# A change to a kernel

A Trainium2 kernel in raw Bass. Each change is traced through the code before it is run; then its result is given, and at the end why.

## The inputs

From the reference program:

~~~python
D_MODEL = 2048
BATCH = 1
SEQ = 512
DEPTH = 1
ATTN_HEAD_DIM = 128
ATTN_WIDTH = D_MODEL // 2
N_ATTN_HEADS = ATTN_WIDTH // ATTN_HEAD_DIM
POOL_WIDTH = D_MODEL // 4
POOL_WINDOWS = (2, 4, 8, 16)
POOL_GROUP = POOL_WIDTH // len(POOL_WINDOWS)
LRU_WIDTH = D_MODEL // 4
N_LRU_BLOCKS = 4
LRU_BLOCK = LRU_WIDTH // N_LRU_BLOCKS
LRU_C = 8.0
CONV_WIDTH = 4
N_IDX_HEADS = 16
IDX_DIM = 64
TOPK_MAX = 256
QUERY_BLOCK = 128
N_BUCKETS = 32
MAX_DISTANCE = 128
MLP_HIDDEN = 4 * D_MODEL
NORM_EPS = 1e-6
COLUMN_SIZES = (ATTN_WIDTH, ATTN_WIDTH, ATTN_WIDTH, N_IDX_HEADS * IDX_DIM, IDX_DIM,
                N_IDX_HEADS, POOL_WIDTH, LRU_WIDTH, LRU_WIDTH)
IN_WIDTH = 3 * ATTN_WIDTH + N_IDX_HEADS * IDX_DIM + IDX_DIM + N_IDX_HEADS + POOL_WIDTH + 2 * LRU_WIDTH
kernel_name = 'hybrid_dsa_pool_rglru_block'
~~~

The reference program's inputs, by name, type and shape:

~~~text
x: float32 [1, 512, 2048]
c: float32 [1, 2048]
positions: int32 [1, 512]
rel_bias: float32 [32, 8]
w_mod: float32 [1, 2048, 12288]
b_mod: float32 [1, 12288]
g_pre_mix: float32 [1, 2048]
g_post_mix: float32 [1, 2048]
g_pre_mlp: float32 [1, 2048]
g_post_mlp: float32 [1, 2048]
w_in: float32 [1, 2048, 5712]
pool_w: float32 [1, 4, 128, 128]
pool_scale: float32 [1, 512]
conv_w: float32 [1, 4, 512]
conv_b: float32 [1, 512]
gate_r_w: float32 [1, 4, 128, 128]
gate_r_b: float32 [1, 512]
gate_i_w: float32 [1, 4, 128, 128]
gate_i_b: float32 [1, 512]
lru_lambda: float32 [1, 512]
g_attn_out: float32 [1, 1024]
g_pool_out: float32 [1, 512]
g_lru_out: float32 [1, 512]
w_out: float32 [1, 2048, 2048]
w_mlp_up: float32 [1, 2048, 8192]
w_mlp_down: float32 [1, 8192, 2048]
~~~

## The kernel

This version passes the check below. Parts that the changes do not touch are left out, as marked.

~~~python
from contextlib import ExitStack
import numpy as np
import concourse.bass as bass
from concourse import mybir
F32 = mybir.dt.float32
F32R = mybir.dt.float32r
BF16 = mybir.dt.bfloat16
I32 = mybir.dt.int32
ALU = mybir.AluOpType
ACT = mybir.ActivationFunctionType
AXX = mybir.AxisListType.X
P = 128
D = 2048
T = 512
KD = D // P
TT = T // P
HEADS, HD = 8, 128
AW = HEADS * HD
IH, ID = 16, 64
# ... lines 20 to 27 left out
NEG = -1e30
TAKEN = -3e38
C_Q, C_K, C_V, C_QI = 0, AW, 2 * AW, 3 * AW
C_KI = C_QI + IH * ID
C_WI = C_KI + ID
C_POOL = C_WI + IH
# ... lines 34 to 38 left out
SG = KD // KS
G_KW, G_QI, G_LRU, G_GATE, G_POOL, G_K, G_Q, G_V = 0, 1, 3, 4, 5, 6, 8, 10
# ... lines 41 to 44 left out
CHUNK = 1024
STEPS = HIDDEN // CHUNK
HT = CHUNK // P
UPG, DNG = CHUNK // 512, D // 512
DS = HT // KS
STEP_SLABS = UPG * SG + DNG * DS
SHIFT1, SCALE1, GATE1, SHIFT2, SCALE2, GATE2 = range(6)
MOD_ORDER = [SCALE1, SHIFT1, GATE1, SCALE2, SHIFT2, GATE2]
# ... lines 53 to 72 stand in the diff
    + [("out0", "AD"), ("out1", "AD"), ("out2", "AD"), ("mod5", "D"), ("out3", "AD")]
)
STAGE = {name: n for n, (name, _) in enumerate(STAGES)}
TURN_HALF = (len(STAGES) + 1) % 2
GROUP_OF = {"s0": 1, "s1": 1} | {f"g{g}": g for g in range(2, PROJ_GROUPS)} | {f"out{d}": PROJ_GROUPS + d for d in range(TT)}
CONV_DONE, U_ARG, SCANNED, GELU_ARG, LRU_DONE, POOL_DIFF, SQ_SUMMED = range(1, 8)
BRANCH_SQ = 10
KW = ID + IH
# ... lines 81 to 83 left out
assert BIAS_FIRST + BIAS_BLOCK * MOD_BLOCKS == N_BIAS
TOPK_AT = 56
PROB_SLOTS, BM_SLOTS = 4, 8
S_BANK, SQ_BANK = 4 * (STAGE["out0"] % 2), 4 * ((STAGE["out0"] + 1) % 2)
O_BANK = SQ_BANK + 1
PT_BANK = (S_BANK + 3, SQ_BANK + 3)
LAG_EXP, LAG_NORM, LAG_TURN, LAG_HI, LAG_LO, LAG_PV = 0, 1, 3, 2, 3, 5
TILE_ORDER = ((0,), (1,), (2,), (3,))
EARLY_SPLITS = RING + (KD - 4) // KS + 1
# ... lines 93 to 101 stand in the diff
    return k % 4 == 3
def steps_by_pool(k):
    return sum(pool_makes(n) for n in range(k))
def bucket_starts():
    exact = NBUCKET // 2
    return [b if b < exact else int(np.ceil(exact * (MAXDIST / exact) ** ((b - exact) / (NBUCKET - exact)) - 1e-9))
            for b in range(NBUCKET)]
def columns():
# ... lines 110 to 119 left out
def build(nc, x, x_turned, columns_in, positions, pos_columns, rel_bias, w_mod_first, w_mod, w_in, w_key,
# ... lines 121 to 130 left out
    with ExitStack() as ctx:
        def sb(name, shape, dt):
            return ctx.enter_context(nc.sbuf_tensor(name, shape, dt))
        def sem(name):
            return ctx.enter_context(nc.semaphore(name))
# ... lines 136 to 138 left out
        ident = sb("ident", [P, P], F32)
# ... lines 140 to 146 left out
        pos_k = sb("pos_k", [P, T], F32)
        pos_q = sb("pos_q", [P, TT], F32)
# ... lines 149 to 156 left out
        w_idx = sb("w_idx", [P, TT, IH], F32)
# ... lines 158 to 167 left out
        def at(kb, name, shape, dt):
            with ExitStack() as e:
                if kb:
                    e.enter_context(nc.sbuf_tensor(f"below_{name}", [P, int(kb * 256)], F32))
                return e.enter_context(nc.sbuf_tensor(name, shape, dt))
# ... lines 173 to 191 left out
        score = at(4, "score", [P, TT, T], F32)
        qi_hi = at(84, "qi_hi", [P, IH // 2, T], F32R)
        qi_lo = at(100, "qi_lo", [P, IH // 2, T], F32R)
        ki_hi = [at(116, "ki_hi0", [P, T], F32R), at(0, "ki_hi1", [P, T], F32R)]
        ki_lo = [at(118, "ki_lo0", [P, T], F32R), at(2, "ki_lo1", [P, T], F32R)]
        relu = at(120, "relu", [P, 2, T], F32)
        widx_t = at(148, "widx_t", [P, T], F32)
# ... lines 199 to 238 left out
        def mod_slot(g):
            n = g - MOD_EARLY
# ... lines 241 to 253 left out
        psum = ctx.enter_context(nc.psum_tensor("psum", [P, 8, 512], F32))
        def bank(stage, b):
            return psum[:, 4 * (stage % 2) + b, :]
        raw_landed = [sem(f"raw_landed{i}") for i in range(RING)]
        hi_ready, lo_pool, lo_dve, slab_used = sem("hi_ready"), sem("lo_pool"), sem("lo_dve"), sem("slab_used")
        stage_done, act_freed, dve_freed = sem("stage_done"), sem("act_freed"), sem("dve_freed")
        dve_chain, act_chain, pool_chain = sem("dve_chain"), sem("act_chain"), sem("pool_chain")
        ident_ready, cols_in, pos_in, x_landed = sem("ident_ready"), sem("cols_in"), sem("pos_in"), [sem(f"x_landed{t}") for t in range(TT)]
        mod_landed, mod_step = [sem(f"mod_landed{i}") for i in range(2)], sem("mod_step")
        ring_landed, ring_used = [sem(f"ring_landed{i}") for i in range(4)], sem("ring_used")
        rows_copied, cols_done = sem("rows_copied"), sem("cols_done")
        c_ready, start_done, xsq_ready, xsum_done, xn_ready = sem("c_ready"), sem("start_done"), sem("xsq_ready"), sem("xsum_done"), sem("xn_ready")
        bias_done, bias_copied, key_copied = sem("bias_done"), sem("bias_copied"), sem("key_copied")
        start_ready = sem("start_ready")
        consts, rb_in, blk_ready, reach_ready = sem("consts"), sem("rb_in"), sem("blk_ready"), sem("reach_ready")
        step_dve, step_pool, step_used = sem("step_dve"), sem("step_pool"), sem("step_used")
        bias_stored = [sem(f"bias_stored{i}") for i in range(2)]
        vec_ready, c_tanh, diag_ready = sem("vec_ready"), sem("c_tanh"), sem("diag_ready")
        root_ready, rinv_ready = sem("root_ready"), sem("rinv_ready")
        mul_ready, h_hi_ready, h_ready = sem("mul_ready"), sem("h_hi_ready"), sem("h_ready")
        turned, turned_used = sem("turned"), sem("turned_used")
# ... lines 275 to 280 stand in the diff
        mask_done, gate_col, gate_stored, g_landed = sem("mask_done"), sem("gate_col"), sem("gate_stored"), sem("g_landed")
        bias_landed = [sem(f"bias_landed{i}") for i in range(BM_SLOTS)]
        bm_ready = sem("bm_ready")
        qk_hi, q_lo_ready, k_lo_ready = sem("qk_hi"), sem("q_lo_ready"), sem("k_lo_ready")
        s_done, max_ready, exp_ready, probs_ready, pt_done, pt_hi_ready, pt_lo_ready = (
            sem("s_done"), sem("max_ready"), sem("exp_ready"), sem("probs_ready"), sem("pt_done"),
            sem("pt_hi_ready"), sem("pt_lo_ready"))
        pv_done, o_ready, sq_ready, sq_used = sem("pv_done"), sem("o_ready"), sem("sq_ready"), sem("sq_used")
        mixed_full, mixed_hi, mixed_ready = sem("mixed_full"), sem("mixed_hi"), sem("mixed_ready")
        x_again, x1_ready, x1_stored = [sem(f"x_again{t}") for t in range(TT)], sem("x1_ready"), [sem(f"x1_stored{t}") for t in range(TT)]
        y2_zero, y2_done, y2_squared = sem("y2_zero"), sem("y2_done"), sem("y2_squared")
        up_relu, up_used, u2_ready = sem("up_relu"), sem("up_used"), sem("u2_ready")
        x1_back, final_ready, out_stored = sem("x1_back"), sem("final_ready"), sem("out_stored")
        class Chain:
            def __init__(self, eng, counter):
                self.eng, self.counter, self.n = eng, counter, 0
            def put(self, instruction):
                instruction.then_inc(self.counter, 1)
                self.n += 1
                return self.n
            def wait(self, n=None):
                self.eng.wait_ge(self.counter, self.n if n is None else n)
            def link(self, instruction):
                self.put(instruction)
                self.wait()
        def slab_source(s):
            g, j = divmod(s, SG)
            if s < 2 * SG:
                j, g = divmod(s, 2)
            k = slice(KS * j, KS * j + KS)
            if g == G_KW:
                return w_key[:, k, :], KW
            if g < PROJ_GROUPS:
                col = {G_QI: C_QI, G_QI + 1: C_QI + 512, G_LRU: C_LRU, G_GATE: C_GATE, G_POOL: C_POOL, G_K: C_K,
# ... lines 315 to 324 left out
        def wait_stage(eng, name):
            if name in GROUP_OF:
                eng.wait_ge(slab_used, SG * (GROUP_OF[name] + 1))
            else:
                counted = [k for k, _ in STAGES if k not in GROUP_OF]
                eng.wait_ge(stage_done, counted.index(name) + 1)
# ... lines 331 to 344 left out
        def _(sp):
# ... lines 346 to 350 left out
            def load_mod(g):
                j, k = divmod(g, KD)
                dst, slot, _ = mod_slot(g)
                if g >= MOD_EARLY + 2:
                    sp.wait_ge(mod_step, g - MOD_EARLY - 1)
                else:
                    sp.wait_ge(ring_used, MOD_EARLY)
                m = MOD_ORDER[j] - 2
                sp.dma_start(dst, w_mod_d[:, k, D * m:D * (m + 1)]).then_inc(mod_landed[slot], 16)
            def load_ring(g):
                b, q = divmod(g, 4)
# ... lines 362 to 365 left out
            for t in range(TT):
                sp.dma_start(x_t[:, 4 * t:4 * t + 4, :], x_turned[:, 4 * t:4 * t + 4, :]).then_inc(x_landed[t], 16)
            for b in range(MOD_BLOCKS):
                for q in range(4):
                    load_ring(4 * b + q)
                load_slab(2 * b)
                load_slab(2 * b + 1)
            for s in range(2 * SG - 2, PROJ_SLABS):
                for g in mods_beside(s):
                    load_mod(g)
                load_slab(s + 2)
                if s == 2 * SG + 2:
# ... lines 378 to 386 stand in the diff
                        sp.dma_start(gates_w[:, k, :, :], w.rearrange("a g c d -> c (a g) d")).then_inc(gates_in, 16)
                if s == 44:
                    sp.wait_ge(gate_col, 1)
                    store_gate(sp, 0)
                if s == 50:
                    sp.dma_start(pool_ws[:], pool_w.rearrange("a g c d -> c (a g) d")).then_inc(pool_in, 16)
            load_slab(PROJ_SLABS + 2)
# ... lines 394 to 399 left out
            for s in range(PROJ_SLABS, MLP0):
# ... lines 401 to 410 left out
                if SG <= k < SG + KD:
                    load_mod(5 * KD + k - SG)
# ... lines 413 to 415 left out
                if k == SG + KD + 1:
                    sp.wait_ge(mod_step, 6 * KD - MOD_EARLY)
                    sp.dma_start(x_in[2][:], x_d[:, 2, :]).then_inc(x_again[2], 16)
            def load_mlp(s, i, local):
                wait_count = MLP0 - PROJ_SLABS - RING + 1 + local
                sp.wait_ge(lo_dve, i * STEP_SLABS + wait_count)
                if local < UPG * SG:
                    g, j = divmod(local, SG)
                    src = w_up_d[:, KS * j:KS * j + KS, bass.ds(i * CHUNK + 512 * g, 512)]
                else:
                    g, j = divmod(local - UPG * SG, DS)
# ... lines 427 to 455 left out
        def _(pool):
# ... lines 457 to 465 left out
            ch.wait()
# ... lines 467 to 473 left out
            ch.wait()
# ... lines 475 to 479 left out
            ch.wait()
# ... lines 481 to 491 left out
            def low(s):
                pool.wait_ge(hi_ready, s + 1)
                n = KW if s < 2 * SG and s % 2 == G_KW else 512
# ... lines 495 to 517 left out
            for it in range(HEADS * TT):
                b = bm[:, it % BM_SLOTS, :]
                pool.wait_ge(bias_landed[it % BM_SLOTS], 16 * (it // BM_SLOTS + 1))
                nc.gpsimd.tensor_tensor(b, b, mask[:, it % TT, :], ALU.add).then_inc(bm_ready, 1)
# ... lines 522 to 535 left out
        def _(pe):
            def begin(n):
                if n >= 2:
                    if freed("A", n - 1):
                        pe.wait_ge(act_freed, freed("A", n - 1))
                    if freed("D", n - 1):
                        pe.wait_ge(dve_freed, freed("D", n - 1))
            def three(o, a_hi, a_lo, b_hi, b_lo, first, last):
                nc.tensor.matmul(o, a_hi, b_hi, start=first, stop=False)
                nc.tensor.matmul(o, a_hi, b_lo, start=False, stop=False)
                return nc.tensor.matmul(o, a_lo, b_hi, start=False, stop=last)
            def weights(slot, j, cols):
                return w_hi[:, slot, j, cols], w_lo[:, slot, j, cols]
            def features_out(stage, slot, j, act, kt, first, last_, tiles=4):
                for b in range(tiles):
                    last = three(bank(stage, b), *weights(slot, j, slice(P * b, P * b + P)),
                                 act[0][:, kt, :], act[1][:, kt, :], first, last_)
                return last
            def tokens_out(stage, slot, j, act, kt, first, last_, tiles=range(TT)):
                for b in tiles:
                    tok = slice(P * b, P * b + P)
# ... lines 557 to 563 stand in the diff
                    wait_lo(pe, s)
                    for k in range(KS):
                        if ready is not None:
                            pe.wait_ge(ready, KS * j + k + 1)
# ... lines 568 to 573 stand in the diff
                pe.wait_ge(mod_step, KD * (j + 1) - MOD_EARLY)
                acc = acc_b if j % 2 else acc_a
                for k in range(KD):
                    last = nc.tensor.matmul(bank(n, 0)[:, k:k + 1], acc[:, P * k:P * k + P], ones[:, 0:1],
                                            start=True, stop=True)
                last.then_inc(stage_done, 1)
            def transposed(o, src, kt):
                for t in range(TT):
# ... lines 582 to 584 left out
            def bias_bank(i):
                o = psum[:, BIAS_BANK[i % 2], :]
                if i >= 2:
                    pe.wait_ge(bias_copied, i - 1)
                for part in range(3):
                    for j in range(4):
                        k = 4 * i + j
                        if part == 0 and pool_makes(k):
                            pe.wait_ge(step_pool, steps_by_pool(k) + 1)
                        elif part == 0:
                            pe.wait_ge(step_dve, k - steps_by_pool(k) + 1)
                        last = nc.tensor.matmul(o[32 * j:32 * j + 32, :], blk_part[:, part, :], steps[:, k % STEP_SLOTS, :],
                                                start=part == 0, stop=part == 2)
                        if part == 2:
# ... lines 599 to 601 left out
            def mod_rows_of(b):
                for q in range(4):
# ... lines 604 to 607 left out
                    for j in range(4):
                        last = nc.tensor.matmul(psum[32 * j:32 * j + 32, MOD_BANK, :], c_pad[:, 4 * q + j, :], mod_ring[:, g % 4, j, :],
                                                start=q == 0, stop=q == 3)
                    last.then_inc(ring_used, 1)
            def mod_columns_of(b):
                pe.wait_ge(rows_copied, b + 1)
                for t in range(4):
                    last = nc.tensor.matmul(psum[:, MOD_BANK, t:t + 1], mod_rows[:, P * t:P * t + P], ones[:, 0:1],
                                            start=True, stop=True)
                last.then_inc(cols_done, 1)
            def first_slabs(b):
                for s, stage, tiles in ((2 * b, STAGE["s0"], 1), (2 * b + 1, STAGE["s1"], 4)):
                    wait_lo(pe, s)
                    for k in range(KS):
                        kt = KS * b + k
                        pe.wait_ge(h_ready, kt + 1)
                        for t in range(tiles):
                            cols = slice(0, KW) if tiles == 1 else slice(P * t, P * t + P)
                            o = psum[0:KW, KI_BANK, :] if tiles == 1 else psum[:, QI_BANK + t, :]
                            last = three(o, *weights(s % RING, k, cols), h_hi[:, kt, :], h_lo[:, kt, :], kt == 0, kt == KD - 1)
                    last.then_inc(slab_used, 1)
            pe.wait_ge(start_ready, 1)
            nc.tensor.matmul(psum[:, BIAS_BANK[0], 0:1], start_row[0:1, :], ones[0:1, 0:1], start=True,
                             stop=True).then_inc(start_done, 1)
            for k in range(KD):
                pe.wait_ge(xsq_ready, k + 1)
                last = nc.tensor.matmul(psum[:, XSUM_BANK, :], ones[:], x_sq[:, k, :], start=k == 0, stop=k == KD - 1)
# ... lines 635 to 639 left out
            for b in range(MOD_BLOCKS):
                i = BIAS_FIRST + BIAS_BLOCK * b
                mod_rows_of(b)
                bias_bank(i)
                bias_bank(i + 1)
                mod_columns_of(b)
                bias_bank(i + 2)
                if b >= 1:
# ... lines 648 to 676 stand in the diff
            pe.wait_ge(branch_dve, CONV_DONE)
            for k, name in enumerate(("rgate", "igate")):
                n = STAGE[name]
                begin(n)
                for b in range(CT):
                    last = nc.tensor.matmul(bank(n, b), gates_w[:, k, b, :], xc[:, b, :], start=True, stop=True)
                last.then_inc(stage_done, 1)
            mod_sum(3)
            group(G_POOL, STAGE["g5"], features_out, h)
            group(G_K, STAGE["g6"], features_out, h)
            group(G_K + 1, STAGE["g7"], features_out, h)
            mod_sum(4)
            group(G_Q, STAGE["g8"], features_out, h)
            group(G_Q + 1, STAGE["g9"], features_out, h)
            n = STAGE["poolmm"]
            begin(n)
            pe.wait_ge(pool_in, 16)
            pe.wait_ge(branch_dve, POOL_DIFF)
            for b in range(CT):
                last = nc.tensor.matmul(bank(n, b), pool_ws[:, b, :], (pool_b, pool_c)[b % 2][:, b, PAD:], start=True,
                                        stop=True)
            last.then_inc(stage_done, 1)
            group(G_V, STAGE["g10"], tokens_out, h)
            n = STAGE["ssq"]
            begin(n)
            pe.wait_ge(branch_dve, SQ_SUMMED)
            for b, sq in enumerate((pool_sq, lru_sq)):
                last = nc.tensor.matmul(bank(n, b), ones[:], sq[:, 0, :], start=True, stop=True)
            last.then_inc(stage_done, 1)
            group(G_V + 1, STAGE["g11"], tokens_out, h)
            pe.wait_ge(act_freed, freed("A", STAGE["ssq"] + 1))
            def scores_of(it):
                hd, t = divmod(it, TT)
# ... lines 710 to 714 left out
                tok = slice(P * t, P * t + P)
                three(psum[:, S_BANK + it % 3, :], q_hi[:, hd % 2, tok], q_lo[:, hd, tok], k_hi[:, hd % 2, :],
                      k_lo[:, hd, :], True, True).then_inc(s_done, 1)
            def transpose_of(it):
                if it == 0:
                    pe.wait_ge(act_freed, freed("A", STAGE["g11"] + 1))
                    pe.wait_ge(dve_freed, freed("D", STAGE["g11"] + 1))
# ... lines 722 to 724 left out
                for k in range(TT):
                    last = nc.tensor.transpose(psum[:, PT_BANK[it % 2], P * k:P * k + P],
                                               probs[:, it % PROB_SLOTS, P * k:P * k + P], ident[:])
                last.then_inc(pt_done, 1)
            def values_of(pair):
                hd, half = divmod(pair, TT // 2)
                if half == 0 and hd >= 2:
                    pe.wait_ge(o_ready, hd - 1)
                pe.wait_ge(pt_lo_ready, 2 * pair + 2)
                cols = slice(HD * hd, HD * hd + HD)
                o = psum[:, O_BANK + hd % 2, 2 * P * half:2 * P * half + 2 * P]
                for k in range(TT):
                    last = three(o, v_hi[:, k, cols], v_lo[:, k, cols], pt_hi[:, pair % 2, k, :], pt_lo[:, pair % 2, k, :],
                                 k == 0, k == TT - 1)
                last.then_inc(pv_done, 1)
            def square_sum(hd):
                pe.wait_ge(sq_ready, hd + 1)
                nc.tensor.matmul(psum[:, SQ_BANK, :], ones[:], attn_sq[:], start=hd == 0, stop=hd == HEADS - 1).then_inc(sq_used, 1)
# ... lines 743 to 757 left out
            for d in range(TT):
                if d < TT - 1:
                    group(PROJ_GROUPS + d, STAGE[f"out{d}"], tokens_out, (m_hi, m_lo),
                          ready=mixed_ready if d == 0 else None, tile=out_tile)
# ... lines 762 to 777 left out
            pe.wait_ge(act_freed, a0)
            pe.wait_ge(dve_freed, d0)
            def turn_x1(kt):
                if kt >= 4:
                    pe.wait_ge(turned_used, kt - 3)
                transposed(psum[:, 4 * TURN_HALF + kt % 4, :], y1, kt).then_inc(turned, 1)
            def mlp_step(i, first_step, stages=UPG + DNG):
                for u in range(stages):
                    if not first_step or u >= UPG:
                        if u < UPG:
                            pe.wait_ge(dve_freed, i * DNG + (d0 - UPG + 1 + u))
                        elif u < 2 * UPG:
                            pe.wait_ge(act_freed, i * UPG + (a0 + 1 + u - UPG))
                        else:
                            pe.wait_ge(dve_freed, i * DNG + (d0 + u - 2 * UPG + 1))
# ... lines 793 to 817 left out
            def last_stage(i):
                u = UPG + DNG - 1
                pe.wait_ge(dve_freed, i * DNG + (d0 + u - 2 * UPG + 1))
# ... lines 821 to 833 left out
        def _(act):
# ... lines 835 to 843 left out
            def done(name):
                wait_stage(act, name)
            def squares(src, dst, col):
                return nc.scalar.activation(dst, src, ACT.Square, accum_out=col)
            def evacuate(name, dst, n, banks):
                done(name)
                for b in banks:
                    ch.put(nc.scalar.activation(dst[:, 4 * n + b, :], bank(STAGE[name], b), ACT.Copy))
                ch.wait()
                act.sem_inc(act_freed, 1)
# ... lines 854 to 871 left out
            nc.scalar.activation(x_root[:], psum[:, XSUM_BANK, :], ACT.Sqrt, bias=eps_c[:], scale=1.0 / D).then_inc(root_ready, 1)
            def bias_store(i):
# ... lines 874 to 876 left out
                nc.scalar.activation(bias_out[:, i % 2, :], psum[:, BIAS_BANK[i % 2], :], ACT.Copy).then_inc(bias_copied, 1)
# ... lines 878 to 883 left out
            for b in range(MOD_BLOCKS):
# ... lines 885 to 888 left out
                nc.scalar.activation(mod_rows[:], psum[:, MOD_BANK, :], ACT.Copy).then_inc(rows_copied, 1)
# ... lines 890 to 899 left out
            def split_to(s, upto):
                while s < upto:
                    split(s)
                    s += 1
                return s
            s = split_to(s, 2 * SG + 3)
            done("s0")
            nc.scalar.activation(ki_hi[0][0:ID, :], psum[0:ID, KI_BANK, :], ACT.Copy).then_inc(act_hi, 1)
            nc.scalar.activation(widx_t[ID:KW, :], psum[ID:KW, KI_BANK, :], ACT.Copy).then_inc(widx_copied, 1)
# ... lines 909 to 939 stand in the diff
            copy_out("g4", lambda b: gate_in[:, b, :])
            act.sem_inc(branch_act, 1)
            for k, (name, dst) in enumerate((("rgate", r_t), ("igate", i_t))):
                done(name)
                for b in range(CT):
                    ch.put(nc.scalar.activation(dst[:, b, :], bank(STAGE[name], b), ACT.Tanh, bias=half_b[:, k, b:b + 1],
                                                scale=0.5))
                ch.wait()
                act.sem_inc(act_freed, 1)
# ... lines 949 to 953 left out
            s = split_to(s, SG * 5 + 5)
# ... lines 955 to 959 left out
            s = split_to(s, SG * 6 + 3)
# ... lines 961 to 966 left out
            s = split_to(s, SG * 7 + 3)
            act.wait_ge(mod_step, MOD_PROJ)
            copy_out("g6", lambda b: k_t[:, b, :])
            s = split_to(s, SG * 8 + 3)
            copy_out("g7", lambda b: k_t[:, 4 + b, :])
            act.wait_ge(dve_freed, freed("D", STAGE["mod4"] + 1))
            s = split_to(s, SG * 9 + 3)
            copy_out("g8", lambda b: q_t[:, b, :], scale=HD ** -0.5)
            s = split_to(s, SG * 10 + 3)
            copy_out("g9", lambda b: q_t[:, 4 + b, :], scale=HD ** -0.5)
            act.wait_ge(mask_done, TT)
            done("poolmm")
            n = STAGE["poolmm"]
            for b in range(CT):
                ch.put(nc.scalar.activation(pool_o[:, b, :], bank(n, b), ACT.Copy, scale=cols("pool_scale")[:, b:b + 1]))
            ch.wait()
            act.sem_inc(act_freed, 1)
# ... lines 984 to 990 left out
            for g in (10, 11):
                s = split_to(s, SG * (g + 1) + 3)
                if g == 10:
                    done("ssq")
                done(f"g{g}")
# ... lines 996 to 998 left out
                for b in range(TT):
                    c0 = 512 * (g - 10)
                    nc.scalar.activation(v_hi[:, b, c0:c0 + 512], bank(STAGE[f"g{g}"], b), ACT.Copy).then_inc(act_hi, 1)
                act.wait_ge(act_hi, 9 + 4 * (g - 9))
                act.sem_inc(act_freed, 1)
                if g == 10:
                    for b in range(2):
                        ch.put(nc.scalar.activation(rnorm[:, b, :], bank(STAGE["ssq"], b), ACT.Sqrt, bias=eps_c[:], scale=1.0 / GW))
                    ch.wait()
                    act.sem_inc(act_freed, 1)
# ... lines 1009 to 1014 left out
            def pt_split(it):
                act.wait_ge(pt_done, it + 1)
                pair, half = divmod(it, 2)
                if pair >= 2:
                    act.wait_ge(pv_done, pair - 1)
                nc.scalar.activation(pt_hi[:, pair % 2, :, P * half:P * half + P],
                                     psum[:, PT_BANK[it % 2], :].rearrange("p (k q) -> p k q", k=TT), ACT.Copy).then_inc(pt_hi_ready, 1)
            def head_out(hd):
                act.wait_ge(pv_done, TT // 2 * (hd + 1))
                nc.scalar.activation(attn[:, hd, :], psum[:, O_BANK + hd % 2, :], ACT.Copy).then_inc(o_ready, 1)
# ... lines 1025 to 1061 left out
            for d in range(TT):
# ... lines 1063 to 1065 left out
                for t in range(TT):
# ... lines 1067 to 1071 left out
                    squares(bank(STAGE[f"out{d}"], t), sq_out[:], stat[:, 3 + d, t:t + 1]).then_inc(out_squared, 1)
# ... lines 1073 to 1079 left out
                act.sem_inc(act_freed, 1)
# ... lines 1081 to 1092 left out
            def up_stage(i, u):
                act.wait_ge(slab_used, i * STEP_SLABS + (MLP0 + SG * (u + 1)))
                for b in range(4):
                    if not isinstance(i, int) or 4 * u + b >= 2:
                        act.wait_ge(up_used, i * HT + (4 * u + b - 1))
                    nc.scalar.activation(u_relu[:, b % 2, :], bank(n0 + u, b), ACT.Relu).then_inc(up_relu, 1)
                act.wait_ge(up_relu, i * HT + (4 * u + 4))
                act.sem_inc(act_freed, 1)
# ... lines 1101 to 1120 left out
        def _(dve):
            ch = Chain(dve, dve_chain)
            V = nc.vector
            def done(name):
                wait_stage(dve, name)
            def free():
                ch.wait()
                dve.sem_inc(dve_freed, 1)
# ... lines 1129 to 1137 left out
            def mod_add(g):
                j, k = divmod(g, KD)
                acc = acc_b if j % 2 else acc_a
                slab, slot, turn = mod_slot(g)
                dve.wait_ge(mod_landed[slot], 16 * (turn + 1))
                if k == 0:
                    if j >= 4:
                        wait_stage(dve, f"mod{j - 2}")
                    if j == 3:
                        for stored in bias_stored:
                            dve.wait_ge(stored, 16 * N_BIAS // 2)
                    V.tensor_scalar(acc[:], slab, c_act[:, k:k + 1], None, ALU.mult).then_inc(mod_step, 1)
                else:
                    dve.wait_ge(mod_step, g - MOD_EARLY)
                    V.scalar_tensor_tensor(acc[:], slab, c_act[:, k:k + 1], acc[:], ALU.mult, ALU.add).then_inc(mod_step, 1)
# ... lines 1153 to 1159 left out
            ch.wait()
# ... lines 1161 to 1166 left out
            ch.wait()
# ... lines 1168 to 1170 left out
            ch.wait()
# ... lines 1172 to 1177 left out
            def bias_steps(i):
                for k in range(4 * i, 4 * i + 3):
                    if k >= STEP_SLOTS:
                        dve.wait_ge(step_used, k - STEP_SLOTS + 1)
                    V.tensor_scalar(steps[:, k % STEP_SLOTS, :], pos_k[:], reach[:, k:k + 1], None, ALU.is_le).then_inc(step_dve, 1)
# ... lines 1183 to 1193 left out
            def mod_columns(b):
# ... lines 1195 to 1198 left out
                V.scalar_tensor_tensor(mul[:, 0, k], mod[:, 0, k], 1.0, cols("g_pre1")[:, k], ALU.add, ALU.mult).then_inc(mul_ready, 1)
# ... lines 1200 to 1214 left out
            def mod_out(j):
                done(f"mod{j}")
                ch.link(V.tensor_tensor(mod[:, j, :], bank(STAGE[f"mod{j}"], 0)[:, 0:KD], cols(f"b_mod{j}"), ALU.add))
                dve.sem_inc(dve_freed, 1)
# ... lines 1219 to 1221 left out
                if j in (0, 3):
                    k = j // 3
                    ch.link(V.scalar_tensor_tensor(mul[:, k, :], mod[:, j, :], 1.0, cols(f"g_pre{k + 1}"), ALU.add, ALU.mult))
                if j in (1, 4):
                    dve.sem_inc(mul_ready, 1)
            def evacuate(name, dst, n, banks):
                done(name)
                for b in banks:
                    ch.put(V.tensor_copy(dst[:, 4 * n + b, :], bank(STAGE[name], b)))
                free()
            def scaled_identity(first, end, at_):
                for t in range(first, end):
                    V.tensor_scalar(diag[:, t, :], ident[:], stat[:, 2, at_ + t:at_ + t + 1], None, ALU.mult).then_inc(diag_ready, 1)
            def h_low(sub, k, src, hi, lo):
                ch.link(V.tensor_scalar(h_full[:, k % 2, :], src, mul[:, sub, k:k + 1], mod[:, (1, 4)[sub], k:k + 1],
                                        ALU.mult, ALU.add))
# ... lines 1238 to 1250 left out
            def beside(s):
                for g in mods_beside(s):
                    mod_add(g)
                if TOPK_AT <= s < TOPK_AT + TT * ROUNDS // 2:
                    for r in (2 * (s - TOPK_AT), 2 * (s - TOPK_AT) + 1):
                        topk_round(*divmod(r, ROUNDS))
            def is_late(t):
                ch.link(V.tensor_scalar(late[:], pos_k[:], pos_q[:, t:t + 1], None, ALU.is_gt))
            def topk_round(t, r):
                ch.link(V.max(top8[:], score[:, t, :]))
                ch.link(V.match_replace(score[:, t, :], top8[:], score[:, t, :], TAKEN))
                if r == ROUNDS - 1:
                    is_late(t)
                    ch.link(V.scalar_tensor_tensor(score[:, t, :], score[:, t, :], TAKEN / 2, late[:], ALU.is_gt, ALU.max))
                    if t == 0:
                        wait_stage(dve, "igate")
                    V.tensor_scalar(mask[:, t, :], score[:, t, :], NEG, None, ALU.mult).then_inc(mask_done, 1)
            def beside_to(s, upto):
                while s < upto:
                    beside(s)
                    s += 1
                return s
            def low(dst, stage, b, hi, signal, n_hi):
                dve.wait_ge(act_hi, n_hi)
                V.tensor_tensor(dst, bank(stage, b), hi.bitcast(F32), ALU.subtract).then_inc(signal, 1)
            s = beside_to(2 * SG, 2 * SG)
            done("s0")
            for k in (0, 1):
                for part in (ki_hi, ki_lo):
                    ch.put(V.memset(part[k][ID * (1 - k):ID * (1 - k) + ID, :].bitcast(F32), 0.0))
            ch.wait()
            dve.wait_ge(act_hi, 1)
            V.tensor_tensor(ki_lo[0][0:ID, :], psum[0:ID, KI_BANK, :], ki_hi[0][0:ID, :].bitcast(F32),
# ... lines 1284 to 1315 stand in the diff
            dve.wait_ge(branch_act, 1)
            taps = cols("conv_w")
            for b in range(CT):
                tap = [taps[:, CT * j + b:CT * j + b + 1] for j in range(4)]
                ch.link(V.tensor_scalar(xc[:, b, :], lru_in[:, b, :], tap[3], cols("conv_b")[:, b:b + 1], ALU.mult, ALU.add))
                for j in (2, 1, 0):
                    w = 3 - j
                    ch.link(V.scalar_tensor_tensor(xc[:, b, w:], lru_in[:, b, :T - w], tap[j], xc[:, b, w:], ALU.mult, ALU.add))
            dve.sem_inc(branch_dve, 1)
            mod_out(2)
            s = beside_to(s, SG * 5 + 3)
            dve.wait_ge(branch_act, 3)
            for b in range(CT):
                ch.put(V.tensor_scalar(r_t[:, b, :], r_t[:, b, :], 1.0, sp_[:, b:b + 1], ALU.add, ALU.mult))
            ch.link(V.scalar_tensor_tensor(xc[:], i_t[:], 1.0, xc[:], ALU.add, ALU.mult))
# ... lines 1331 to 1333 left out
            ch.link(V.scalar_tensor_tensor(xc[:], i_t[:], 1.0, xc[:], ALU.add, ALU.mult))
            dve.wait_ge(branch_act, 5)
            ch.link(V.tensor_tensor(xc[:], xc[:], lru_in[:], ALU.mult))
            for b in range(CT):
                ch.put(V.tensor_tensor_scan(r_t[:, b, :], i_t[:, b, :], xc[:, b, :], 0.0, ALU.mult, ALU.add))
            ch.wait()
            dve.sem_inc(branch_dve, 1)
            s = beside_to(s, SG * 5 + 6)
            dve.wait_ge(branch_act, 6)
            ch.link(V.tensor_scalar(i_t[:], i_t[:], 0.044715, 1.0, ALU.mult, ALU.add))
            ch.link(V.tensor_tensor(i_t[:], i_t[:], gate_in[:], ALU.mult))
            dve.sem_inc(branch_dve, 1)
            s = beside_to(s, SG * 6)
            dve.wait_ge(branch_act, 7)
            ch.link(V.scalar_tensor_tensor(gate_in[:], lru_in[:], 1.0, gate_in[:], ALU.add, ALU.mult))
# ... lines 1349 to 1355 stand in the diff
            dve.wait_ge(branch_act, 8)
            src, dst, w = pool_u, pool_b, 1
            for b in range(CT):
                ch.link(V.tensor_tensor(dst[:, b:, PAD:], src[:, b:, PAD:], src[:, b:, PAD - w:PAD - w + T], ALU.add))
                src, dst, w = dst, (pool_c if dst is pool_b else pool_b), 2 * w
            for b in range(CT):
                win = 2 ** (b + 1)
                o = (pool_b, pool_c)[b % 2]
# ... lines 1364 to 1367 left out
            s = beside_to(s, SG * 8 + 2)
            mod_out(4)
            s = beside_to(s, TOPK_AT + TT * ROUNDS // 2)
            dve.wait_ge(branch_act, BRANCH_SQ)
            for n in (CT // 2, CT // 4):
                for sq in (pool_sq, lru_sq):
                    ch.put(V.tensor_tensor(sq[:, 0:n, :], sq[:, 0:n, :], sq[:, n:2 * n, :], ALU.add))
                ch.wait()
# ... lines 1376 to 1379 left out
            for g in (10, 11):
                done(f"g{g}")
# ... lines 1382 to 1384 left out
                for b in range(TT):
                    c0 = 512 * (g - 10)
                    k = 4 * (g - 10) + b
                    low(v_lo[:, b, c0:c0 + 512], STAGE[f"g{g}"], b, v_hi[:, b, c0:c0 + 512], idx_ready, 10 + k)
                dve.wait_ge(idx_ready, 9 + 4 * (g - 9))
                dve.sem_inc(dve_freed, 1)
                if g == 10:
                    dve.wait_ge(root_ready, 2)
                    for k, (o, g) in enumerate(((pool_o, "g_pool"), (lru_o, "g_lru"))):
                        ch.link(V.reciprocal(rnorm[:, k, :], rnorm[:, k, :]))
                        for b in range(CT):
                            ch.put(V.scalar_tensor_tensor(o[:, b, :], o[:, b, :], cols(g)[:, b:b + 1], rnorm[:, k, :],
                                                          ALU.mult, ALU.mult))
                    ch.wait()
# ... lines 1399 to 1403 left out
            def logits(it):
                hd, t = divmod(it, TT)
# ... lines 1406 to 1410 left out
                V.tensor_tensor_reduce(out=probs[:, j, :], in0=psum[:, S_BANK + it % 3, :], in1=bm[:, it % BM_SLOTS, :], scale=-1.0,
                                       scalar=3e38, op0=ALU.add, op1=ALU.min, accum_out=nmax[:, j:j + 1]).then_inc(max_ready, 1)
# ... lines 1413 to 1417 left out
            def pt_split(it):
                dve.wait_ge(pt_hi_ready, it + 1)
                pair, half = divmod(it, 2)
                q = slice(P * half, P * half + P)
                V.tensor_tensor(pt_lo[:, pair % 2, :, q], psum[:, PT_BANK[it % 2], :].rearrange("p (k q) -> p k q", k=TT),
                                pt_hi[:, pair % 2, :, q].bitcast(F32), ALU.subtract).then_inc(pt_lo_ready, 1)
# ... lines 1424 to 1461 left out
            for d in range(TT):
# ... lines 1463 to 1472 left out
                for t in range(TT):
# ... lines 1474 to 1479 left out
                    if d == TT - 1:
# ... lines 1481 to 1483 left out
                        V.scalar_tensor_tensor(y1[:, t, :], y1[:, t, :], stat[:, 2, t:t + 1], x_in[t][:], ALU.mult,
                                               ALU.add).then_inc(x1_ready, 1)
# ... lines 1486 to 1518 left out
            def add_stage(i, d, last_step=False):
                dve.wait_ge(slab_used, i * STEP_SLABS + (MLP0 + UPG * SG + DS * (d + 1)))
                for t in range(TT):
# ... lines 1522 to 1528 left out
                    else:
                        last = V.tensor_tensor(y, y, bank(n0 + UPG + d, t), ALU.add)
                    if last_step:
                        last.then_inc(y2_done, 1)
                    elif t == TT - 1:
                        last.then_inc(dve_freed, 1)
                if last_step:
                    dve.wait_ge(y2_done, TT * d + TT)
                    dve.sem_inc(dve_freed, 1)
# ... lines 1538 to 1564 left out
            for t in range(TT):
                dve.wait_ge(tile_done, TT - 1 + t + 1)
                y = y2[:, t, 512 * d:512 * d + 512]
                V.tensor_tensor(y, y, bank(n0 + UPG + d, t), ALU.add).then_inc(y2_done, 1)
# ... lines 1569 to 1574 left out
                for half in (slice(0, D // 2), slice(D // 2, D)):
                    V.scalar_tensor_tensor(x1_in[:, t, half], y2[:, t, half], stat[:, 2, t:t + 1], x1_in[:, t, half], ALU.mult,
                                           ALU.add).then_inc(final_ready, 1)
# ... lines 1578 to 1615 left out
~~~

## The check

Each version is built for the chip and then run in the instruction-level simulator with its race detector on. The run must end, and the outputs must be finite and agree with the reference within bounds. A version can fail by a data race, a semaphore race, a deadlock, NaN or inf, wrong values, a read of memory that it has not written, or a refusal by the build. The simulator fills memory that was never written with NaN and refuses most reads of bytes that still belong to an earlier tile.

## Change 1, to the kernel above

~~~diff
--- before.py
+++ after.py
@@ -53,20 +53,18 @@
 MOD_EARLY = 2 * KD
 MOD_BLOCKS = KD // KS
 MOD_PROJ = 3 * KD
-MOD_DOTS = 3 * SG
-MOD_AGAIN = 3 * SG + 3
+MOD_AGAIN = 4 * SG
+MOD_MORE = 3 * SG
 def mods_beside(s):
-    if 2 * SG <= s < 3 * SG:
+    if 2 * SG <= s < 4 * SG:
         i = s - 2 * SG
         first = MOD_EARLY + 3 * (i // 2) + 2 * (i % 2)
         return [first] if i % 2 else [first, first + 1]
-    if MOD_AGAIN <= s < MOD_AGAIN + 2 * KD:
-        return [MOD_EARLY + KD + s - MOD_AGAIN]
+    if MOD_AGAIN <= s < MOD_AGAIN + MOD_MORE:
+        return [MOD_EARLY + MOD_MORE + s - MOD_AGAIN]
     return []
-DOTS_MOD = MOD_EARLY + 3 * SG // 2
 STAGES = (
     [("s0", "AD"), ("s1", "AD"), ("g2", "AD"), ("widx", "D")]
-    + [(f"dots{n}", "A") for n in range(TT * IH // 4)]
     + [("g3", "A"), ("mod2", "D"), ("g4", "A"), ("rgate", "A"), ("igate", "A"), ("mod3", "D"), ("g5", "A"), ("g6", "A"),
        ("g7", "A"), ("mod4", "D"), ("g8", "A"), ("g9", "A"), ("poolmm", "A"), ("g10", "AD"), ("ssq", "A"),
        ("g11", "AD")]
@@ -93,9 +91,16 @@
 assert EARLY_SPLITS <= SG + 3
 def freed(who, n):
     return sum(who in by for _, by in STAGES[:n])
+DOT_PAIRS = TT * IH // 2
+PAIRS_AFTER = (2,) * SG + (3, 3) + (2,) * (SG - 3) + (0,)
+assert sum(PAIRS_AFTER) == DOT_PAIRS and sum(PAIRS_AFTER[:SG]) == DOT_PAIRS // 2
+DOT_BANK = 4
 def dots_of(n):
-    pair, n = divmod(n, 2 * IH)
-    return 2 * pair + n % 2, n // 2
+    return n % TT, n // TT
+def pairs_after(i):
+    return range(sum(PAIRS_AFTER[:i]), sum(PAIRS_AFTER[:i + 1]))
+def dot_bank(k):
+    return DOT_BANK + k % 4
 def out_tile(n):
     return (n + HEADS) % KD
 def pool_makes(k):
@@ -275,6 +280,7 @@
         act_hi = sem("act_hi")
         idx_ready, widx_copied = sem("idx_ready"), sem("widx_copied")
         relu_ready, relu_used, score_done = sem("relu_ready"), sem("relu_used"), sem("score_done")
+        dots_done = sem("dots_done")
         gates_in, pool_in = sem("gates_in"), sem("pool_in")
         branch_act, branch_dve = sem("branch_act"), sem("branch_dve")
         out_squared, tile_done = sem("out_squared"), sem("tile_done")
@@ -378,9 +384,6 @@
                     sp.wait_ge(idx_ready, 1)
                     sp.dma_start(ki_hi[1][ID:P, :].bitcast(F32), ki_hi[0][0:ID, :].bitcast(F32)).then_inc(key_copied, 16)
                     sp.dma_start(ki_lo[1][ID:P, :].bitcast(F32), ki_lo[0][0:ID, :].bitcast(F32)).then_inc(key_copied, 16)
-                if s == MOD_DOTS:
-                    for t in range(TT):
-                        load_mod(DOTS_MOD + t)
                 if s == MOD_AGAIN + 1:
                     sp.wait_ge(score_done, 1)
                     for k, w in enumerate((gate_r_w, gate_i_w)):
@@ -557,7 +560,7 @@
                     last = three(bank(stage, b), act[0][:, kt, tok], act[1][:, kt, tok],
                                  *weights(slot, j, slice(0, 512)), first, last_)
                 return last
-            def group(g, stage, emit, act, ready=None, tile=lambda n: n, **how):
+            def group(g, stage, emit, act, ready=None, tile=lambda n: n, after=lambda j: None, **how):
                 begin(stage)
                 for j in range(SG):
                     s = g * SG + j
@@ -568,6 +571,7 @@
                         n = KS * j + k
                         last = emit(stage, s % RING, k, act, tile(n), n == 0, n == KD - 1, **how)
                     last.then_inc(slab_used, 1)
+                    after(j)
             def mod_sum(j):
                 n = STAGE[f"mod{j}"]
                 begin(n)
@@ -648,29 +652,41 @@
                     first_slabs(b - 1)
             first_slabs(MOD_BLOCKS - 1)
             h = (h_hi, h_lo)
-            group(G_QI + 1, STAGE["g2"], features_out, h)
-            n = STAGE["widx"]
-            begin(n)
-            pe.wait_ge(widx_copied, 1)
-            for t in range(TT):
-                last = nc.tensor.transpose(bank(n, 0)[:, IH * t:IH * t + IH], widx_t[ID:KW, P * t:P * t + P],
-                                           ident[ID:KW, ID:KW])
-            last.then_inc(stage_done, 1)
-            pe.wait_ge(key_copied, 32)
-            for m in range(TT * IH // 4):
-                if m == 0:
+            def key_weights():
+                n = STAGE["widx"]
+                begin(n)
+                pe.wait_ge(widx_copied, 1)
+                for t in range(TT):
+                    last = nc.tensor.transpose(bank(n, 2)[:, IH * t:IH * t + IH], widx_t[ID:KW, P * t:P * t + P],
+                                               ident[ID:KW, ID:KW])
+                last.then_inc(stage_done, 1)
+            def dots_pair(n):
+                if n == 0:
+                    pe.wait_ge(key_copied, 32)
                     pe.wait_ge(idx_ready, 1 + IH // 4)
-                elif dots_of(4 * m)[1] == IH // 2:
+                elif n == 1:
+                    pe.wait_ge(dve_freed, freed("D", STAGE["widx"] + 1))
+                elif n >= 2:
+                    pe.wait_ge(relu_ready, 2 * n - 2)
+                if n == DOT_PAIRS // 2:
                     pe.wait_ge(idx_ready, 1 + IH // 2)
-                n = STAGE[f"dots{m}"]
-                begin(n)
-                for b in range(4):
-                    t, hd = dots_of(4 * m + b)
+                for k in (2 * n, 2 * n + 1):
+                    t, hd = dots_of(k)
                     tok = slice(P * t, P * t + P)
-                    last = three(bank(n, b), qi_hi[:, hd // 2, tok], qi_lo[:, hd // 2, tok], ki_hi[hd % 2][:],
+                    last = three(psum[:, dot_bank(k), :], qi_hi[:, hd // 2, tok], qi_lo[:, hd // 2, tok], ki_hi[hd % 2][:],
                                  ki_lo[hd % 2][:], True, True)
-                last.then_inc(stage_done, 1)
-            group(G_LRU, STAGE["g3"], features_out, h)
+                last.then_inc(dots_done, 1)
+            def after_g2(j):
+                if j == 0:
+                    key_weights()
+                for n in pairs_after(j):
+                    dots_pair(n)
+            def after_g3(j):
+                for n in pairs_after(SG + j):
+                    dots_pair(n)
+            group(G_QI + 1, STAGE["g2"], features_out, h, after=after_g2)
+            group(G_LRU, STAGE["g3"], features_out, h, after=after_g3)
+            pe.wait_ge(relu_ready, 2 * DOT_PAIRS)
             mod_sum(2)
             group(G_GATE, STAGE["g4"], features_out, h)
             pe.wait_ge(gates_in, 32)
@@ -909,31 +925,32 @@
             act.wait_ge(widx_copied, 1)
             act.wait_ge(act_hi, 1)
             act.sem_inc(act_freed, 1)
-            for g in (1, 2):
-                s = split_to(s, SG * (g + 1) + 3)
+            def relus(pairs):
+                for n in pairs:
+                    act.wait_ge(dots_done, n + 1)
+                    for k in (2 * n, 2 * n + 1):
+                        if k >= 2:
+                            act.wait_ge(relu_used, k - 1)
+                        nc.scalar.activation(relu[:, k % 2, :], psum[:, dot_bank(k), :], ACT.Relu).then_inc(relu_ready, 1)
+            def index_high(g):
                 done("s1" if g == 1 else "g2")
                 for b in range(4):
                     o = psum[:, QI_BANK + b, :] if g == 1 else bank(STAGE["g2"], b)
                     nc.scalar.activation(qi_hi[:, 4 * (g - 1) + b, :], o, ACT.Copy).then_inc(act_hi, 1)
                 act.wait_ge(act_hi, 1 + 4 * g)
                 act.sem_inc(act_freed, 1)
-            for m in range(TT * IH // 4):
-                done(f"dots{m}")
-                for b in range(4):
-                    k = 4 * m + b
-                    if k >= 2:
-                        act.wait_ge(relu_used, k - 1)
-                    nc.scalar.activation(relu[:, k % 2, :], bank(STAGE[f"dots{m}"], b), ACT.Relu).then_inc(relu_ready, 1)
-                act.wait_ge(relu_ready, 4 * m + 4)
-                act.sem_inc(act_freed, 1)
+            index_high(1)
+            for j in range(2 * SG):
+                s = split_to(s, 2 * SG + 4 + j)
+                if j == SG - 1:
+                    index_high(2)
+                relus(pairs_after(j))
             def copy_out(name, dst, scale=1.0):
                 done(name)
                 for b in range(4):
                     ch.put(nc.scalar.activation(dst(b), bank(STAGE[name], b), ACT.Copy, scale=scale))
                 ch.wait()
                 act.sem_inc(act_freed, 1)
-            s = split_to(s, SG * 4 + 3)
-            act.wait_ge(score_done, 1)
             copy_out("g3", lambda b: lru_in[:, b, :])
             act.sem_inc(branch_act, 1)
             s = split_to(s, SG * 5 + 3)
@@ -1284,32 +1301,35 @@
                             ALU.subtract).then_inc(idx_ready, 1)
             dve.wait_ge(idx_ready, 1)
             dve.sem_inc(dve_freed, 1)
-            for g in (1, 2):
-                s = beside_to(s, SG * (g + 1) + (3 if g == 2 else 0))
+            def index_low(g):
                 done("s1" if g == 1 else "g2")
                 for b in range(4):
                     k = 4 * (g - 1) + b
                     low(qi_lo[:, k, :], STAGE["s1" if g == 1 else "g2"], b, qi_hi[:, k, :], idx_ready, 2 + k)
                 dve.wait_ge(idx_ready, 1 + 4 * g)
                 dve.sem_inc(dve_freed, 1)
+            def add_dots(pairs):
+                for n in pairs:
+                    for k in (2 * n, 2 * n + 1):
+                        t, hd = dots_of(k)
+                        dve.wait_ge(relu_ready, k + 1)
+                        if hd:
+                            dve.wait_ge(relu_used, k - TT + 1)
+                        V.scalar_tensor_tensor(score[:, t, :], relu[:, k % 2, :], w_idx[:, t, hd:hd + 1], score[:, t, :],
+                                               ALU.mult, ALU.add).then_inc(relu_used, 1)
+            index_low(1)
+            for t in range(TT):
+                ch.put(V.tensor_scalar(score[:, t, :], pos_k[:], pos_q[:, t:t + 1], NEG, ALU.is_gt, ALU.mult))
             done("widx")
             for t in range(TT):
-                ch.put(V.tensor_scalar(w_idx[:, t, :], bank(STAGE["widx"], 0)[:, IH * t:IH * t + IH], (IH * ID) ** -0.5, None,
+                ch.put(V.tensor_scalar(w_idx[:, t, :], bank(STAGE["widx"], 2)[:, IH * t:IH * t + IH], (IH * ID) ** -0.5, None,
                                        ALU.mult))
             free()
-            for k in range(TT * IH):
-                t, hd = dots_of(k)
-                if k % (2 * IH) == 0:
-                    for u in (t, t + 1):
-                        ch.put(V.tensor_scalar(score[:, u, :], pos_k[:], pos_q[:, u:u + 1], NEG, ALU.is_gt, ALU.mult))
-                    ch.wait()
-                dve.wait_ge(relu_ready, k + 1)
-                if hd:
-                    dve.wait_ge(relu_used, k - 1)
-                V.scalar_tensor_tensor(score[:, t, :], relu[:, k % 2, :], w_idx[:, t, hd:hd + 1], score[:, t, :], ALU.mult,
-                                       ALU.add).then_inc(relu_used, 1)
-                if k % IH == IH - 1:
-                    mod_add(DOTS_MOD + k // IH)
+            for j in range(2 * SG):
+                s = beside_to(s, 2 * SG + j + 1)
+                if j == SG - 1:
+                    index_low(2)
+                add_dots(pairs_after(j))
             dve.wait_ge(relu_used, TT * IH)
             dve.sem_inc(score_done, 1)
             s = beside_to(s, SG * 4 + 3)
@@ -1349,7 +1369,7 @@
             wait_stage(dve, "mod3")
             ch.link(V.scalar_tensor_tensor(lru_o[:], r_t[:], 0.5, gate_in[:], ALU.mult, ALU.mult))
             dve.sem_inc(branch_dve, 1)
-            s = beside_to(s, MOD_AGAIN + 2 * KD)
+            s = beside_to(s, MOD_AGAIN + MOD_MORE)
             for t_ in (pool_u, pool_b, pool_c):
                 ch.put(V.memset(t_[:, :, 0:PAD], 0.0))
             ch.wait()
~~~

### Trace

1. Hunks, in order.
- Constants: `MOD_DOTS` and `DOTS_MOD` go, `MOD_AGAIN` becomes `4 * SG`, `MOD_MORE = 3 * SG` is new, `mods_beside` covers `2*SG..4*SG`, and the `dots{n}` entries leave `STAGES`.
- New helpers: `DOT_PAIRS`, `PAIRS_AFTER`, `DOT_BANK`, `pairs_after`, `dot_bank`, and a new `dots_of` order.
- New semaphore `dots_done`.
- SP: the `MOD_DOTS` loads are removed; the gate loads move to `s == MOD_AGAIN + 1`.
- PE: `group` takes `after`; `key_weights` (PSUM `bank(n, 2)`) and `dots_pair` (banks 4 to 7) run inside g2 and g3; a wait on `relu_ready` precedes `mod_sum(2)`.
- ScalarE: `relus` and `index_high` are interleaved with splits.
- VectorE: `index_low` and `add_dots` are interleaved with `beside_to`; `score` is seeded earlier; `w_idx` is read from bank index 2.
- VectorE tail: `beside_to(s, MOD_AGAIN + MOD_MORE)`.

2. Are the constants consistent? `KD` is 16. The assert `sum(PAIRS_AFTER[:SG]) == DOT_PAIRS // 2` gives `2*SG == 16` with `DOT_PAIRS = 4*16//2 = 32`, so `SG` is 8. The whole tuple sums to 16 + 6 + 10 + 0 = 32 and has 8 + 2 + 5 + 1 = 16 entries, one for each j of `range(2 * SG)`. Both asserts hold.

3. Are all modulation slabs still covered once? For s from 16 to 31, eight pairs of s give three slabs each: 24 slabs, g = 32 to 55. For s from 32 to 55, `MOD_EARLY + 24 + s - 32` gives g = 56 to 79. Together that is 48, which is `MOD_PROJ`. SP loads and VectorE adds use the same function, so their order agrees. `mod_sum(2)` needs `mod_step` 16, reached at s = 26; `mod_sum(3)` needs 32, reached at s = 39, inside `beside_to(s, SG * 5 + 3)`. Coverage is right. Whether `acc_b`, now written from s = 26, overlies the dots buffers stands in left-out lines and stays open.

4. Stage numbers after the change: s0 = 0, s1 = 1, g2 = 2, widx = 3, g3 = 4. Sixteen stages were removed, an even number, so bank parity is kept. g2 and g3 use banks 0 to 3. Stage widx has the upper half, so `bank(n, 2)` is bank 6. Dots use `4 + k % 4`, banks 4 to 7. So dots never touch the banks in which g2 and g3 accumulate, and the `first_mm` clearing, which the Trainium skill's PSUM page gives per bank and quadrant, does not reach an open g2 group.

5. Is bank 6 free when `key_weights` runs? `begin(3)` waits `freed("A", 2) = 2` and `freed("D", 2) = 2`. ScalarE increments after s0 and at the end of `index_high(1)`; VectorE after s0 and at the end of `index_low(1)`. Banks 4 to 7 held s1's query index rows, and both engines have read them by then. Bank 6 is free.

6. First trip of `dots_pair`. `after_g2(0)` runs after slab 16 and calls `key_weights()`, then `pairs_after(0) = range(0, 2)`, pairs 0 and 1.
Pair 0 waits `key_copied` 32 and `idx_ready` 5. The copies need only `idx_ready` 1 on SP, and five is reached by `index_low(1)`. It writes banks 4 and 5 and raises `dots_done` to 1.
ScalarE in j = 0 splits up to s < 20, then `relus` waits `dots_done` 1 and runs k = 0 and 1. VectorE adds those and raises `relu_used` to 2. Nothing printed blocks pair 0.

7. Pair 1 takes the branch
`elif n == 1: pe.wait_ge(dve_freed, freed("D", STAGE["widx"] + 1))`.
`freed` counts `STAGES[:4]`: s0 "AD", s1 "AD", g2 "AD", widx "D". The wait is for `dve_freed >= 4`. Does VectorE reach 4 by then?
Its increments in new program order are: after s0, `dve.sem_inc(dve_freed, 1)`, value 1; end of `index_low(1)`, value 2; `free()` after the `w_idx` copies, value 3. The fourth is the end of `index_low(2)`, called only at `if j == SG - 1`, that is j = 7.
So the widx release is the third in time, while the count in stage order makes it the fourth.

8. Can `index_low(2)` run while PE is held there? It begins with `done("g2")`. `GROUP_OF["g2"]` is 2, so `wait_stage` asks `slab_used >= 8 * 3 = 24`. PE raises `slab_used` to 17 after g2's j = 0 and is then inside `after(j)` in front of pair 1. Slabs 17 to 23 come later in the same PE program, behind the blocked wait, so `slab_used` stays 17.

9. VectorE also stops before reaching j = 7. In j = 0, `add_dots(range(0, 2))` reaches k = 2 with `dve.wait_ge(relu_ready, 3)`. ScalarE produces that only after `act.wait_ge(dots_done, 2)`, which is pair 1's increment. PE waits for VectorE's fourth release, VectorE waits for ScalarE's third relu, and ScalarE waits for PE's pair 1. The ring is closed.

10. Could another increment of `dve_freed` supply the missing one? The printed ones are s0, `index_low`, `free`, `mod_out`, `evacuate` and later stages. `mod_out(2)` stands after the dots. Lines 1129 to 1214 are partly left out; an earlier extra release there would shift every `begin` of the passing version by one, making its releases early, and nothing printed suggests it. The earlier code released g2 before widx, so 4 was the right count for that order; the new order breaks it.

11. Remaining places. `elif n >= 2: pe.wait_ge(relu_ready, 2 * n - 2)` at n = 2 asks 2, so banks 4 and 5 have been read; at n = 31 it asks 60, releasing banks 6 and 7 of pair 29. `relu` slots are guarded by `relu_used >= k - 1`. `add_dots` waits `relu_used >= k - 3` for the same t four steps earlier, the right accumulation order. Pair 16, first of g3, waits `idx_ready` 9, which `index_low(2)` gives. `score` seeds go through `ch.put` and `free()` waits for them. These close.

12. Weighing. The early write of `acc_b` and the earlier seed of `score` depend on unseen addresses and are only possible faults. The wait of pair 1 is certain on every schedule: a needed value of 4 against a reachable 3, with the fourth behind the waiter itself. The forecast is that the run stops in g2's first `after` and never ends.

Verdict before the run: it deadlocks (chance of passing: 4 in 100).

### Result

The version deadlocked.

~~~text
DeadlockException: Deadlock detected!
simulate(): machine quiescent with 23 timeline(s) still parked — deadlock:
  core 0 I-11039: parked on SemWait { wait: SyncWait { sync_type: semaphore, id: 162, ant_name: Some("relu_ready"), wait_mode: sem_ge_imm, wait_value: Some(1), wait_reg: None }, receive_overhead_ns: 7 }
  core 0 I-1133: parked on SemWait { wait: SyncWait { sync_type: semaphore, id: 104, ant_name: Some("hi_ready"), wait_mode: sem_ge_imm, wait_value: Some(21), wait_reg: None }, receive_overhead_ns: 35 }
[cut]
~~~

## Trying a fix

The cut message shows `relu_ready` waiting for 1 and `hi_ready` for 21, so no relu ran: pair 0 already hangs. Before the key copies, at `if s == 2 * SG + 2:`, SP needs `load_mod(36)`, which waits `mod_step` 3. VectorE's j = 0 supplies 2; `mod_add(34)` stands behind `add_dots`, which needs `relu_ready` 1, hence `dots_done` and `key_copied` 32. The interleaving set off this ring; the copies must precede that load. One iteration earlier suffices, after slab 18, which ScalarE splits before the key. Behind it lies the ring of steps 7 to 9: pair 1 needs 3 releases, `freed("D", STAGE["widx"])`. The same count slip lets g3's `begin` pass on the widx release while VectorE may read g2's banks; g3 needs 4.

~~~diff
--- before.py
+++ after.py
@@ -381,5 +381,5 @@
                     load_mod(g)
                 load_slab(s + 2)
-                if s == 2 * SG + 2:
+                if s == 2 * SG + 1:
                     sp.wait_ge(idx_ready, 1)
                     sp.dma_start(ki_hi[1][ID:P, :].bitcast(F32), ki_hi[0][0:ID, :].bitcast(F32)).then_inc(key_copied, 16)
@@ -666,5 +666,5 @@
                     pe.wait_ge(idx_ready, 1 + IH // 4)
                 elif n == 1:
-                    pe.wait_ge(dve_freed, freed("D", STAGE["widx"] + 1))
+                    pe.wait_ge(dve_freed, freed("D", STAGE["widx"]))
                 elif n >= 2:
                     pe.wait_ge(relu_ready, 2 * n - 2)
@@ -686,4 +686,5 @@
                     dots_pair(n)
             group(G_QI + 1, STAGE["g2"], features_out, h, after=after_g2)
+            pe.wait_ge(dve_freed, freed("D", STAGE["widx"] + 1))
             group(G_LRU, STAGE["g3"], features_out, h, after=after_g3)
             pe.wait_ge(relu_ready, 2 * DOT_PAIRS)
~~~

At s = 17 SP needs only `mod_step` 1, given by VectorE before any dot, so the copies reach pair 0. Pair 1 then waits for the third release, and g3 for the fourth, which `index_low(2)` gives without g3. Later loads need only slabs added in the same j. Open risks are hidden overlays: `acc_b` is written during the dots, and `copy_out("g3")` no longer waits for `score_done`. They keep the chance moderate. Chance of passing: 76 in 100.

The patched version passed the check.

The run confirms that the deadlock is gone, on the simulator only; the patched version was not run on a chip. It does not prove the two `dve_freed` hunks, which no run tested alone. The patch cures the fault and keeps the interleaving; g3 gives up only an early start over banks that VectorE may still be reading. The overlay risks named in the forecast rest on left-out lines, and the pass shows no fault from them.

## Why change 1 failed

The deciding rule comes from the code: a queue runs in order, and this ring has no outside increment. In the passing kernel the same copy lines were safe because VectorE went through s = 26 before its first dots wait.

The second rule is that a total of releases names a particular one only if the count follows the order in which they are made. Before the change VectorE released g2 and then widx, the order of `STAGES`; after it, widx comes first. The counts for pair 1 and for g3 therefore each named the other's release.

A chip would hang too: the Trainium skill's page Debugging Trainium Hangs lists unsatisfiable semaphore waits as a cause of hangs.

The trace in hindsight. The outcome was reached by a wrong cause.

Step 6 is false: "Nothing printed blocks pair 0" overlooks what stands on SP ahead of the key copies, and its `relu_used` 2 is not reached. Step 8's "in front of pair 1" should be pair 0, and step 9's "k = 2 with `dve.wait_ge(relu_ready, 3)`" should be k = 0 and 1.

Step 7's count, 4 against 3, holds: it is a second deadlock further on, which the failing run did not reach. Step 12 is therefore wrong to rest the stop in g2's first `after` on the wait of pair 1: PE stops before it, at pair 0's wait for `key_copied`. Step 11's "These close" passes over g3's `begin`, whose count of 3 the widx release could complete while VectorE may still read g2's banks, once pair 1 waits only for the third release.

Step 3's `acc_b` doubt rested on left-out lines. The patch does not touch it, and the pass settles it for the simulator only.

To carry over. When work on one engine is interleaved more finely, check every queue that carries a needed transfer for earlier waits in its program order, and recount what each counter has reached at that point.
